# A change to a kernel

A Trainium2 kernel in Tile. Each change is traced through the code before it is run; then its result is given, and at the end why.

## The reference

~~~python
import math
import jax, jax.numpy as jnp
from jax import lax
import numpy as np
D_MODEL = 1024
BATCH = 1
SEQ = 2048
DEPTH = 1
CHUNK = 64
Q_BLOCK = 128
SB_HEADS = 16
SB_HEAD_DIM = 64
SB_WIDTH = SB_HEADS * SB_HEAD_DIM
CV_WIDTH = D_MODEL
CV_KERNEL = 31
LN_EPS = 1e-5
DEEPNORM_ALPHA = (2.0 * DEPTH) ** 0.25
DEEPNORM_BETA = (8.0 * DEPTH) ** -0.25
SPLIT_SIZES = (SB_WIDTH, SB_WIDTH, SB_WIDTH, SB_WIDTH, CV_WIDTH, CV_WIDTH, CV_WIDTH, D_MODEL, D_MODEL)
IN_WIDTH = sum(SPLIT_SIZES)
SPLIT_POINTS = tuple(int(i) for i in np.cumsum(SPLIT_SIZES)[:-1])
kernel_name = "stickbreak_conformer_gated_hybrid"
def _layer_norm(x, g, b):
    xf = x.astype(jnp.float32)
    mu = jnp.mean(xf, axis=-1, keepdims=True)
    var = jnp.mean(jnp.square(xf - mu), axis=-1, keepdims=True)
    y = (xf - mu) * lax.rsqrt(var + LN_EPS) * g.astype(jnp.float32) + b.astype(jnp.float32)
    return y.astype(x.dtype)
def _stick_breaking_attention(q, k, v):
    seq = q.shape[1]
    scale = 1.0 / math.sqrt(q.shape[-1])
    qf = q.astype(jnp.float32) * scale
    kf = k.astype(jnp.float32)
    vf = v.astype(jnp.float32)
    outs = []
    for start in range(0, seq, Q_BLOCK):
        end = start + Q_BLOCK
        logits = jnp.einsum('bqhd,bkhd->bhqk', qf[:, start:end], kf[:, :end])
        t_idx = start + jnp.arange(Q_BLOCK)[:, None]
        s_idx = jnp.arange(end)[None, :]
        mask = s_idx < t_idx
        log_not_beta = jnp.where(mask, jax.nn.log_sigmoid(-logits), 0.0)
        later = lax.cumsum(log_not_beta, axis=3, reverse=True) - log_not_beta
        weights = jnp.where(mask, jnp.exp(jax.nn.log_sigmoid(logits) + later), 0.0)
        outs.append(jnp.einsum('bhqk,bkhd->bqhd', weights, vf[:, :end]))
    return jnp.concatenate(outs, axis=1).astype(q.dtype)
def _causal_depthwise_conv(u, w, b):
    kw = w.shape[0]
    y = lax.conv_general_dilated(
        u, w[:, None, :].astype(u.dtype), window_strides=(1,), padding=[(kw - 1, 0)],
        dimension_numbers=('NWC', 'WIO', 'NWC'), feature_group_count=u.shape[-1])
    return y + b.astype(u.dtype)
def _hybrid_layer(x, w_in, w_sb_proj, conv_w, conv_b, conv_ln_g, conv_ln_b,
                  w_cv_proj, w_out, ln_g, ln_b):
    bsz, seq, _ = x.shape
    h = x @ w_in
    q, k, v, z_sb, c_val, c_gate, z_cv, g_sb, g_cv = jnp.split(h, SPLIT_POINTS, axis=-1)
    to_heads = lambda t: t.reshape(bsz, seq, SB_HEADS, SB_HEAD_DIM)
    o_sb = _stick_breaking_attention(to_heads(q), to_heads(k), to_heads(v)).reshape(bsz, seq, SB_WIDTH)
    y_sb = (o_sb * jax.nn.silu(z_sb)) @ w_sb_proj
    u = c_val * jax.nn.sigmoid(c_gate)
    u = _causal_depthwise_conv(u, conv_w, conv_b)
    u = jax.nn.silu(_layer_norm(u, conv_ln_g, conv_ln_b))
    y_cv = (u * jax.nn.silu(z_cv)) @ w_cv_proj
    merged = jax.nn.sigmoid(g_sb) * y_sb + jax.nn.sigmoid(g_cv) * y_cv
    return _layer_norm(DEEPNORM_ALPHA * x + merged @ w_out, ln_g, ln_b)
def setup_inputs(seed: int = 0) -> dict:
    key = jax.random.key(seed)
    ks = jax.random.split(key, 14)
    n = lambda kk, shape: jax.random.normal(kk, shape, dtype=jnp.float32)
    x = n(ks[0], (BATCH, SEQ, D_MODEL))
    ln_in_g = 1.0 + 0.02 * n(ks[1], (D_MODEL,))
    ln_in_b = 0.02 * n(ks[2], (D_MODEL,))
    w_in = n(ks[3], (DEPTH, D_MODEL, IN_WIDTH)) * D_MODEL ** -0.5
    w_sb_proj = n(ks[4], (DEPTH, SB_WIDTH, D_MODEL)) * (SB_WIDTH ** -0.5) * DEEPNORM_BETA
    conv_w = n(ks[5], (DEPTH, CV_KERNEL, CV_WIDTH)) * CV_KERNEL ** -0.5
    conv_b = 0.02 * n(ks[6], (DEPTH, CV_WIDTH))
    conv_ln_g = 1.0 + 0.02 * n(ks[7], (DEPTH, CV_WIDTH))
    conv_ln_b = 0.02 * n(ks[8], (DEPTH, CV_WIDTH))
    w_cv_proj = n(ks[9], (DEPTH, CV_WIDTH, D_MODEL)) * (CV_WIDTH ** -0.5) * DEEPNORM_BETA
    w_out = n(ks[10], (DEPTH, D_MODEL, D_MODEL)) * (D_MODEL ** -0.5) * DEEPNORM_BETA
    ln_post_g = 1.0 + 0.02 * n(ks[11], (DEPTH, D_MODEL))
    ln_post_b = 0.02 * n(ks[12], (DEPTH, D_MODEL))
    return {"x": x, "ln_in_g": ln_in_g, "ln_in_b": ln_in_b, "w_in": w_in,
            "w_sb_proj": w_sb_proj, "conv_w": conv_w, "conv_b": conv_b,
            "conv_ln_g": conv_ln_g, "conv_ln_b": conv_ln_b, "w_cv_proj": w_cv_proj,
            "w_out": w_out, "ln_post_g": ln_post_g, "ln_post_b": ln_post_b}
def reference(x, ln_in_g, ln_in_b, w_in, w_sb_proj, conv_w, conv_b, conv_ln_g, conv_ln_b,
              w_cv_proj, w_out, ln_post_g, ln_post_b):
    h = _layer_norm(x, ln_in_g, ln_in_b)
    for l in range(DEPTH):
        h = _hybrid_layer(h, w_in[l], w_sb_proj[l], conv_w[l], conv_b[l], conv_ln_g[l],
                          conv_ln_b[l], w_cv_proj[l], w_out[l], ln_post_g[l], ln_post_b[l])
    return h
_first_inputs = setup_inputs
def setup_inputs(seed=0):
    import zlib
    import numpy as np
    out = dict(_first_inputs(seed))
    spreads = {}
    factors = {'ln_in_b': 2.759,
     'conv_b': 8.0,
     'conv_ln_g': 8.0,
     'conv_ln_b': 8.0,
     'ln_post_g': 2.829,
     'ln_post_b': 2.887}
    for name, (base, spread) in spreads.items():
        noise = np.random.default_rng([zlib.crc32(name.encode()), seed]).standard_normal(out[name].shape)
        drawn = base * np.exp(spread * noise) if base else spread * noise
        out[name] = __import__('jax').numpy.asarray(drawn.astype(out[name].dtype))
    for name, factor in factors.items():
        out[name] = (out[name] * factor).astype(out[name].dtype)
    return out
_narrow_inputs = setup_inputs
def setup_inputs(seed=0):
    out = dict(_narrow_inputs(seed))
    wider = {'conv_ln_g': 6.74, 'conv_ln_b': 7.01, 'ln_post_g': 3.18, 'ln_post_b': 3.18}
    for name, times in wider.items():
        mean = out[name].mean()
        out[name] = (mean + times * (out[name] - mean)).astype(out[name].dtype)
    return out
_drawn_inputs = setup_inputs
def setup_inputs(seed=0):
    import zlib
    import numpy as np
    out = dict(_drawn_inputs(seed))
    spreads = {}
    factors = {}
    for name, (base, spread) in spreads.items():
        noise = np.random.default_rng([zlib.crc32(name.encode()), seed]).standard_normal(out[name].shape)
        drawn = base * np.exp(spread * noise) if base else spread * noise
        out[name] = __import__('jax').numpy.asarray(drawn.astype(out[name].dtype))
    for name, factor in factors.items():
        out[name] = (out[name] * factor).astype(out[name].dtype)
    return out
~~~

## The kernel

This version passes the check below.

~~~python
from contextlib import ExitStack
import concourse.bass as bass
import concourse.tile as tile
from concourse import mybir
from concourse.masks import make_identity
from concourse._compat import with_exitstack
F32 = mybir.dt.float32
F32R = mybir.dt.float32r
AF = mybir.ActivationFunctionType
ALU = mybir.AluOpType
P = 128
S = 2048
D = 1024
KB = D // P
CH = 512
NCH = S // CH
HALF = 1024
NPAIR = 8
KW = 31
EPS = 1e-5
ALPHA = 2.0 ** 0.25
QS = 0.125
LOW = 10_000_000
NBW = 4
LEAD = 5.0
QW = 256
COL_Q, COL_K, COL_V, COL_Z, COL_CV, COL_CG, COL_ZC, COL_GS, COL_GC = [i * D for i in range(9)]
@with_exitstack
def layer_kernel(ctx: ExitStack, tc, x, w_in, w_sb, w_cv, w_out, vecs, cw, rows, out):
    nc = tc.nc
    PS = bass.MemoryType.PSUM
    ctx.enter_context(tc.manual_schedule(engines={mybir.EngineType.PE}))
    const = ctx.enter_context(tc.tile_pool(name="const", bufs=1))
    ident = const.tile([P, P], F32, name="ident")
    make_identity(nc, ident)
    ones = const.tile([P, P], F32, name="ones")
    nc.gpsimd.memset(ones, 1.0 / D)
    vec = const.tile([P, 5, KB], F32, name="vec")
    nc.sync.dma_start(out=vec, in_=vecs)
    g_in, b_in, c_b, c_g, c_lb = (vec[:, i, :] for i in range(5))
    cwt = const.tile([P, KB, KW], F32, name="cwt")
    nc.sync.dma_start(out=cwt, in_=cw)
    csum = const.tile([P, KB, (KW + 1) // 2], F32, name="csum")
    nc.vector.tensor_copy(out=csum, in_=cwt[:, :, KW - 1::-2])
    nc.vector.tensor_tensor(out=csum[:, :, :KW // 2], in0=csum[:, :, :KW // 2], in1=cwt[:, :, KW - 2::-2], op=ALU.add)
    mhalf = const.tile([P, 1], F32, name="mhalf")
    nc.gpsimd.memset(mhalf, -0.5)
    mrs = const.tile([P, S // P, 2], F32, name="mrs")
    def dram(shape, dt, name):
        return tc.dram_tile(shape, dt, name=name)
    def dma(dst, src):
        nc.sync.dma_start(out=dst.bitcast(F32) if dst.dtype == F32R else dst,
                          in_=src.bitcast(F32) if src.dtype == F32R else src)
    CM = [(c, m) for c in range(NCH) for m in range(KB)]
    asb = {(c, m): dram([P, CH], F32, f"asb{c}_{m}") for c, m in CM}
    acv = {(c, m): dram([P, CH], F32, f"acv{c}_{m}") for c, m in CM}
    mdr = {(c, m): dram([P, CH], F32, f"mdr{c}_{m}") for c, m in CM}
    pdr = {(c, m): dram([P, CH], F32, f"pdr{c}_{m}") for c, m in CM}
    qdr = {(c, m): dram([2, P, CH], F32R, f"qdr{c}_{m}") for c, m in CM}
    kdr = {(c, m): dram([2, P, CH], F32R, f"kdr{c}_{m}") for c, m in CM}
    vdr = {(c, m, a): dram([P, 4, P], F32R, f"vdr{c}_{m}_{a}") for c, m in CM for a in (0, 1)}
    gat = {(c, m, e): dram([P, CH], F32, f"gat{c}_{m}{e}") for c, m in CM for e in ("s", "c", "z", "b", "u")}
    xdr = {(c, e): dram([P, KB, CH], F32R, f"xdr{c}_{e}") for c in (2, 3) for e in (0, 1)}
    ydr = {(h, m): dram([P, 2, HALF // 2], F32, f"ydr{h}_{m}") for h in (0, 1) for m in range(KB)}
    ydq = {(h, m): dram([P, 2, HALF // 2], F32, f"ydq{h}_{m}") for h in (0, 1) for m in range(KB)}
    def split(src, hi, lo):
        nc.scalar.activation(hi, src, AF.Copy)
        nc.vector.tensor_tensor(out=lo, in0=src, in1=hi.bitcast(F32), op=ALU.subtract)
    def rsqrt_eps(dst, var, n):
        nc.gpsimd.tensor_scalar(out=dst, in0=var, scalar1=EPS, scalar2=None, op0=ALU.add)
        nc.gpsimd.tensor_tensor(out=dst, in0=dst, in1=mhalf.to_broadcast([P, n]), op=ALU.pow)
    xa = ctx.enter_context(tc.tile_pool(name="xa", bufs=2))
    wp = ctx.enter_context(tc.tile_pool(name="wp", bufs=2))
    sg_p = ctx.enter_context(tc.tile_pool(name="sg", bufs=2))
    cv_p = ctx.enter_context(tc.tile_pool(name="cv", bufs=1))
    sm = ctx.enter_context(tc.tile_pool(name="sm", bufs=4))
    mm_p = ctx.enter_context(tc.tile_pool(name="mmp", bufs=2, space=PS))
    tp_p = ctx.enter_context(tc.tile_pool(name="tpp", bufs=2, space=PS))
    def st(dt=F32):
        return sg_p.tile([P, CH], dt, name="st", tag="st", bufs=6)
    def tpt():
        return tp_p.tile([P, CH], F32, name="tp")
    def load_w(src, col):
        hi = wp.tile([P, KB, P], F32R, name="whi", bufs=2)
        lo = wp.tile([P, KB, P], F32R, name="wlo", bufs=2)
        for g in range(2):
            ks = slice(g * 4, g * 4 + 4)
            raw = wp.tile([P, 4, P], F32, name="wraw", bufs=2)
            nc.sync.dma_start(out=raw, in_=src.rearrange("(kb p) n -> p kb n", p=P)[:, ks, col:col + P])
            split(raw, hi[:, ks], lo[:, ks])
        return hi, lo
    class Fill:
        def __init__(self):
            self.pieces = []
            self.blocks = []
            self.later = []
        def add(self, cost, fn):
            self.pieces.append((cost, fn))
            for e in self.later:
                e[0] -= 1
            due = [e[1] for e in self.later if e[0] <= 0]
            self.later = [e for e in self.later if e[0] > 0]
            self.pieces += due
        def delay(self, n, cost, fn):
            self.later.append([n, (cost, fn)])
        def parts(self, src, col, xs, use):
            b = {"src": (src, col)}
            me = len(self.blocks)
            self.blocks.append(b)
            def weights(n):
                if n < len(self.blocks) and "w" not in self.blocks[n]:
                    self.blocks[n]["w"] = load_w(*self.blocks[n]["src"])
            def chunk(c, acts):
                box = {}
                def piece(g):
                    if g == 0:
                        weights(me)
                        box["ps"] = mm_p.tile([P, CH], F32, name="mm")
                    if g == 2:
                        weights(me + 1)
                    wh, wl = b["w"]
                    xh, xl = acts()
                    for kb in (2 * g, 2 * g + 1):
                        for n, (l, r) in enumerate(((wh, xh), (wh, xl), (wl, xh))):
                            nc.tensor.matmul(box["ps"], lhsT=l[:, kb], rhs=r[:, kb], start=(kb == 0 and n == 0),
                                             stop=(kb == KB - 1 and n == 2))
                    if g == 3:
                        with tc.high_priority(offset=500):
                            use(c, box["ps"])
                return [(1.3, lambda g=g: piece(g)) for g in range(4)]
            return [chunk(c, acts) for c, acts in xs]
        def extend(self, pieces):
            for p_ in pieces:
                self.add(*p_)
        def block(self, src, col, xs, use, after=None):
            for (c, _), p_ in zip(xs, self.parts(src, col, xs, use)):
                self.extend(p_)
                if after:
                    after(self, c)
        def pair(self, one, two, between=()):
            (a0, a1), (b0, b1) = self.parts(*one), self.parts(*two)
            for k, p_ in enumerate(between):
                self.delay(1 + k, *p_)
            self.extend(a0 + b0)
            assert not between or not self.later
            self.extend(b1 + a1)
    xt = {}
    def half(h):
        return (2 * h + 1, 2 * h)
    def xs(h):
        return [(c, lambda c=c: xt[c]) for c in half(h)]
    def prep(c):
        rows_ = []
        def load():
            for j in range(4):
                rb = c * 4 + j
                bs = sm.tile([P, 2, 6], F32, name="bs")
                xr = [kv.tile([P, CH], F32, name="xr", tag="k2" if j < 2 else "v2", bufs=8) for _ in range(2)]
                for q in range(2):
                    nc.sync.dma_start(out=xr[q], in_=x[rb * P:(rb + 1) * P, q * CH:(q + 1) * CH])
                    nc.vector.bn_stats(out=bs[:, q], in_=xr[q])
                nc.vector.bn_aggr(out=mrs[:, rb], in_=bs)
                rsqrt_eps(mrs[:, rb, 1:2], mrs[:, rb, 1:2], 1)
                for q in range(2):
                    nc.vector.tensor_scalar(out=xr[q], in0=xr[q], scalar1=mrs[:, rb, 0:1], scalar2=mrs[:, rb, 1:2],
                                            op0=ALU.subtract, op1=ALU.mult)
                rows_.append(xr)
        def turn(kb):
            if kb == 0:
                xt[c] = (xa.tile([P, KB, CH], F32R, name="xh"), xa.tile([P, KB, CH], F32R, name="xl"))
            xh, xl = xt[c]
            tp = tpt()
            for j in range(4):
                nc.tensor.transpose(out=tp[:, j * P:(j + 1) * P],
                                    in_=rows_[j][kb // 4][:, kb % 4 * P:(kb % 4 + 1) * P], identity=ident)
            f = st()
            nc.scalar.activation(f, tp, AF.Identity, scale=g_in[:, kb:kb + 1], bias=b_in[:, kb:kb + 1])
            split(f, xh[:, kb], xl[:, kb])
            if c >= 2 and kb == KB - 1:
                dma(xdr[c, 0], xh)
                dma(xdr[c, 1], xl)
        return load, [(0.44, lambda kb=kb: turn(kb)) for kb in range(KB)]
    def reprep(c):
        xt[c] = (xa.tile([P, KB, CH], F32R, name="xh"), xa.tile([P, KB, CH], F32R, name="xl"))
        for e in range(2):
            dma(xt[c][e], xdr[c, e])
    def use_qk(dr, i):
        def use(c, ps):
            hi, lo = st(F32R), st(F32R)
            split(ps, hi, lo)
            dma(dr[c, i][0], hi)
            dma(dr[c, i][1], lo)
        return use
    def block_v(F, i, h):
        vs = {}
        def use(c, ps):
            vs[c] = st()
            nc.scalar.activation(vs[c], ps, AF.Copy)
        def turn(c):
            tp = tpt()
            for j in range(4):
                nc.tensor.transpose(out=tp[:, j * P:(j + 1) * P], in_=vs[c][:, j * P:(j + 1) * P], identity=ident)
            for a in range(2):
                t = st(F32R)
                tv = t.rearrange("p (b e d) -> p b e d", b=4, e=2)
                split(tp.rearrange("p (b e d) -> p b e d", b=4, e=2)[:, :, a], tv[:, :, a], tv[:, :, 1 - a])
                dma(vdr[c, i, a], tv.rearrange("p b e d -> p b (e d)"))
        F.block(w_in, COL_V + i * P, xs(h), use, after=lambda F, c: F.delay(3, 0.44, lambda: turn(c)))
    def silu_to(i, e):
        def use(c, ps):
            s = st()
            nc.scalar.activation(s, ps, AF.Sigmoid)
            nc.vector.tensor_tensor(out=s, in0=ps, in1=s, op=ALU.mult)
            dma(gat[c, i, e], s)
        return use
    def sig_to(i, e):
        def use(c, ps):
            s = st()
            nc.scalar.activation(s, ps, AF.Sigmoid)
            dma(gat[c, i, e], s)
        return use
    def even_odd(t):
        return t.rearrange("p (e n) -> p n e", e=2)
    def block_u(F, m, h):
        sg = {}
        def use_g(c, ps):
            sg[c] = sg_p.tile([P, CH], F32, name="gt", bufs=2)
            nc.scalar.activation(sg[c], ps, AF.Sigmoid)
        def use_v(c, ps):
            u = st()
            nc.vector.tensor_tensor(out=even_odd(u), in0=ps, in1=sg[c], op=ALU.mult)
            dma(gat[c, m, "u"], u)
            if c == 2 * h:
                slow.extend(conv(m, h))
        F.block(w_in, COL_CG + m * P, xs(h), use_g)
        F.block(w_in, COL_CV + m * P, xs(h), use_v)
    H0, H1 = (KW + 1) // 2, KW // 2
    HN = HALF // 2
    def conv(m, h):
        n = HN + H1
        def load():
            u = cv_p.tile([P, 2, HN + H0], F32, name="cu")
            for q in range(2):
                dma(u[:, :, q * 256:(q + 1) * 256], gat[2 * h + q, m, "u"].rearrange("p (e n) -> p e n", e=2))
            if h == 1:
                nc.gpsimd.memset(u[:, :, HN:HN + H1], 0.0)
            else:
                dma(u[:, :, HN:HN + H1], gat[2, m, "u"].rearrange("p (e n) -> p e n", e=2)[:, :, :H1])
            return u
        def run():
            u = load()
            for _ in range(4):
                yield
            d0 = cv_p.tile([P, n], F32, name="cd")
            y = cv_p.tile([P, 2, HN], F32, name="cy")
            u0, u1, y0, y1 = u[:, 0], u[:, 1], y[:, 0], y[:, 1]
            nc.vector.tensor_scalar(out=y1, in0=u1[:, :HN], scalar1=csum[:, m, 0:1], scalar2=c_b[:, m:m + 1],
                                    op0=ALU.mult, op1=ALU.add)
            yield
            def tap(dst, src, j, t, first):
                nc.vector.scalar_tensor_tensor(out=dst, in0=src[:, j:j + HN], scalar=t, in1=first, op0=ALU.mult, op1=ALU.add)
            for j in range(1, H0):
                tap(y1, u1, j, csum[:, m, j:j + 1], y1)
                yield
            nc.vector.tensor_tensor(out=d0, in0=u0[:, :n], in1=u1[:, :n], op=ALU.subtract)
            yield
            nc.vector.tensor_tensor(out=u1[:, :n - 1], in0=u0[:, 1:n], in1=u1[:, :n - 1], op=ALU.subtract)
            yield
            for j in range(H0):
                tap(y0, d0, j, cwt[:, m, KW - 1 - 2 * j:KW - 2 * j], y0 if j else y1)
                yield
            for j in range(H1):
                tap(y1, u1, j, cwt[:, m, KW - 2 - 2 * j:KW - 1 - 2 * j], y1)
                yield
            dma(ydr[h, m], y)
        return [run()]
    def conv_ln(c):
        nb = CH // P
        sums = []
        box = {}
        hs = slice(c % 2 * 256, c % 2 * 256 + 256)
        h = c // 2
        def add_sums(n, src):
            if len(sums) == n:
                sums.append(sg_p.tile([P, CH], F32, name="sum", bufs=1))
                nc.vector.tensor_copy(out=sums[n], in_=src)
            else:
                nc.vector.tensor_tensor(out=sums[n], in0=src, in1=sums[n], op=ALU.add)
        def copied(ps):
            dst = sg_p.tile([P, CH], F32, name="mu", bufs=1)
            nc.scalar.activation(dst, ps, AF.Copy)
            return dst
        def s1(m):
            y = st()
            dma(y.rearrange("p (e n) -> p e n", e=2), ydr[h, m][:, :, hs])
            add_sums(0, y)
        def s2(m):
            y = st()
            dma(y.rearrange("p (e n) -> p e n", e=2), ydr[h, m][:, :, hs])
            nc.vector.tensor_tensor(out=y, in0=y, in1=box["mu"], op=ALU.subtract)
            dma(ydq[h, m][:, :, hs], y.rearrange("p (e n) -> p e n", e=2))
            nc.scalar.activation(y, y, AF.Square)
            add_sums(1, y)
        def m1():
            ps = tpt()
            nc.tensor.matmul(ps, lhsT=ones, rhs=sums[0], start=True, stop=True)
            box["mu"] = copied(ps)
        def m2():
            ps = tpt()
            for b in range(nb):
                nc.tensor.matmul(ps[:, b:b + 1], lhsT=sums[1][:, b * P:(b + 1) * P], rhs=ones[:, 0:1], start=True, stop=True)
            v = sm.tile([P, nb], F32, name="var", bufs=2)
            nc.vector.tensor_copy(out=v, in_=ps[:, :nb])
            rsqrt_eps(v, v, nb)
            box["v"] = v
        def m3():
            ps = tpt()
            for b in range(nb):
                rb = sm.tile([P, P], F32, name="rb", bufs=1)
                nc.vector.tensor_copy(out=rb, in_=box["v"][:, b:b + 1].to_broadcast([P, P]))
                nc.tensor.matmul(ps[:, b * P:(b + 1) * P], lhsT=rb, rhs=ident, start=True, stop=True)
            box["rs"] = copied(ps)
        def s3(m):
            y, s, z = st(), st(), st()
            dma(y.rearrange("p (e n) -> p e n", e=2), ydq[h, m][:, :, hs])
            dma(z, gat[c, m, "z"])
            nc.vector.tensor_tensor(out=y, in0=y, in1=box["rs"], op=ALU.mult)
            nc.scalar.activation(s, y, AF.Sigmoid, scale=c_g[:, m:m + 1], bias=c_lb[:, m:m + 1])
            nc.scalar.activation(y, y, AF.Identity, scale=c_g[:, m:m + 1], bias=c_lb[:, m:m + 1])
            nc.vector.tensor_tensor(out=y, in0=y, in1=s, op=ALU.mult)
            nc.vector.tensor_tensor(out=z, in0=even_odd(y), in1=z, op=ALU.mult)
            dma(acv[c, m], z)
        wait = [lambda: None] * 2
        return ([(lambda m=m: s1(m)) for m in range(KB)] + wait + [m1] + [(lambda m=m: s2(m)) for m in range(KB)] + wait + [m2]
                + wait + [m3] + [(lambda m=m: s3(m)) for m in range(KB)])
    def attention(at, kv, lg_p, pv_p):
        dd = at.tile([P, HALF + 1], F32, name="dd", bufs=1)
        nc.gpsimd.memset(dd, 0.0)
        nc.vector.tensor_copy(out=dd[:, 1:129], in_=ident)
        zero = at.tile([P, 1], F32, name="zero", bufs=1)
        nc.gpsimd.memset(zero, 0.0)
        og = {}
        def head(i, a, h):
            k2, v2, qd, ql = {}, {}, {}, {}
            chunks = half(h)
            def load():
                for c in chunks:
                    qs = slice(a * 64, a * 64 + 64)
                    qd[c] = kv.tile([P, CH], F32R, name="qd", bufs=4)
                    for e in range(2):
                        dma(qd[c][e * 64:e * 64 + 64], qdr[c, i][0][qs])
                    ql[c] = kv.tile([64, CH], F32R, name="ql", bufs=4)
                    dma(ql[c], qdr[c, i][1][qs])
                for c in ([1, 0, 2, 3] if h == 0 else [3, 2]):
                    k2[c] = kv.tile([P, CH], F32R, name="k2", bufs=8)
                    for e in range(2):
                        dma(k2[c][e * 64:e * 64 + 64], kdr[c, i][e][qs])
                    v2[c] = kv.tile([P, 4, P], F32R, name="v2", bufs=8)
                    dma(v2[c], vdr[c, i, a])
            po = {}
            steps = []
            for qc in (2 * chunks[0] + 1, 2 * chunks[0], 2 * chunks[1] + 1, 2 * chunks[1]):
                r0 = qc * QW
                pieces = [(r0, HALF), (HALF, S)] if h == 0 else [(r0, S)]
                prev = {}
                for pi, (lo, hi) in enumerate(pieces):
                    steps.append(make_step(i, a, qc, lo, hi, pi == 0, pi == len(pieces) - 1, k2, v2, qd, ql, po, prev,
                                           load if not steps else None))
            return steps
        def make_step(i, a, qc, lo, hi, diag, last, k2, v2, qd, ql, po, prev, load):
            c, q = qc // 2, qc % 2
            hs = slice(a * 64, a * 64 + 64)
            ls = slice(64 - a * 64, 128 - a * 64)
            tiles = {}
            items_l = []
            for j in range(2):
                s0 = lo + (j * P if diag else 0)
                segs = []
                s = s0
                while s < hi:
                    e = min(hi, (s // CH + 1) * CH)
                    segs.append((s, e))
                    s = e
                for n, (s, e) in enumerate(segs):
                    def fn(j=j, s0=s0, s=s, e=e, first=(n == 0), end=(n == len(segs) - 1)):
                        if load and first and j == 0:
                            load()
                        if first:
                            nb = at.tile([P, HALF + 1], F32, name="nb", bufs=NBW)
                            be = at.tile([P, HALF], F32, name="be", bufs=2)
                            tiles[j] = nb, be
                            if diag:
                                nc.gpsimd.memset(nb[:, 0:1], 0.0)
                            else:
                                nc.gpsimd.tensor_copy(out=nb[:, 0:1], in_=prev[j])
                        nb, be = tiles[j]
                        w = e - s
                        kc, ko = s // CH, s % CH
                        js = slice(q * QW + j * P, q * QW + (j + 1) * P)
                        lg = lg_p.tile([P, CH], F32, name="lg")
                        nc.tensor.matmul(lg[:, :w], lhsT=qd[c][:, js], rhs=k2[kc][:, ko:ko + w], start=True, stop=False)
                        nc.tensor.matmul(lg[:, :w], lhsT=ql[c][:, js], rhs=k2[kc][0:64, ko:ko + w], start=False, stop=True)
                        o = s - s0
                        nc.scalar.activation(nb[:, 1 + o:1 + o + w], lg[:, :w], AF.Sigmoid, scale=-QS)
                        nc.scalar.activation(be[:, o:o + w], lg[:, :w], AF.Sigmoid, scale=QS)
                        if end:
                            w = hi - s0
                            n = w if last else w + 1
                            nc.vector.tensor_tensor_scan(
                                out=nb[:, :n], data0=nb[:, :n], data1=dd[:, :n] if diag else zero.to_broadcast([P, n]),
                                initial=1.0, op0=ALU.mult, op1=ALU.add)
                            if not last:
                                prev[j] = nb[:, w:w + 1]
                            nc.vector.tensor_tensor(out=nb[:, :w], in0=nb[:, :w], in1=be[:, :w], op=ALU.mult)
                    items_l.append((0.43 * (e - s) / CH, fn))
            items_t = []
            nt = (hi - lo) // 256
            for t in range(nt):
                box = {}
                def turn(t=t, box=box):
                    tp = tpt()
                    at_ = 0
                    box["mm"] = []
                    for sb in (1, 0):
                        off = t * 256 + sb * P
                        o0 = at_
                        for j in range(2):
                            if diag and j * P > off:
                                continue
                            so = off - (j * P if diag else 0)
                            nc.tensor.transpose(out=tp[:, at_:at_ + P], in_=tiles[j][0][:, so:so + P], identity=ident)
                            at_ += P
                        box["mm"].append((lo + off, o0, at_ - o0))
                    th = at.tile([P, CH], F32R, name="th", bufs=2)
                    tl = at.tile([P, CH], F32R, name="tl", bufs=2)
                    with tc.high_priority(offset=500):
                        split(tp[:, :at_], th[:, :at_], tl[:, :at_])
                    box["t"] = th, tl
                def pv(t=t, box=box):
                    if c not in po:
                        po[c] = pv_p.tile([P, CH], F32, name="pv")
                    o = po[c][:, q * QW:(q + 1) * QW]
                    for n, (s, o0, w) in enumerate(box["mm"]):
                        lv = v2[s // CH][:, (s % CH) // P]
                        for e, tt in enumerate(box["t"]):
                            nc.tensor.matmul(o[:, :w], lhsT=lv, rhs=tt[:, o0:o0 + w],
                                             start=(diag and t == 0 and n == 0 and e == 0),
                                             stop=(last and t == nt - 1 and n == 1 and e == 1))
                    if last and t == nt - 1 and q == 0:
                        with tc.high_priority(offset=500):
                            done(i, a, c, po.pop(c), hs, ls)
                items_t.append(((0.33 if diag and t == 0 else 0.44, turn), (0.33 if diag and t == 0 else 0.44, pv)))
            return items_l, items_t
        def done(i, a, c, ps, hs, ls):
            s = st()
            if a == 0:
                og[i, c] = sg_p.tile([P, CH], F32, name="og", bufs=2)
            g = og[i, c]
            nc.scalar.activation(s[hs], ps[ls], AF.Copy)
            nc.vector.tensor_tensor(out=g[hs], in0=ps[hs], in1=s[hs], op=ALU.add)
            if a == 1:
                z = st()
                dma(z, gat[c, i, "b"])
                nc.vector.tensor_tensor(out=g, in0=g, in1=z, op=ALU.mult)
                dma(asb[c, i], g)
        return head
    def weave_attention(steps):
        ls = []
        pos = 0
        for n, (li, ti) in enumerate(steps):
            for k, it in enumerate(li):
                ls.append((pos + k * len(ti) / len(li) - LEAD, n, it))
            pos += len(ti)
        outl, np_ = [], 0
        queue = []
        pos = 0
        tile_of = []
        for n, (li, ti) in enumerate(steps):
            for t, (turn, pv) in enumerate(ti):
                while np_ < len(ls):
                    p, m, it = ls[np_]
                    if not (m <= n or (p <= pos and 2 * (m + 1) <= 2 * n + NBW)):
                        break
                    outl.append((n, m, it))
                    np_ += 1
                if len(queue) == 2:
                    outl.append((n, n, queue.pop(0)))
                outl.append((n, n, turn))
                queue.append(pv)
                pos += 1
        return outl + [(n, n, it) for it in queue]
    acts = {}
    def load_acts(key, src, c):
        def load(m):
            if m == 0:
                acts[key] = xa.tile([P, KB, CH], F32R, name="xh"), xa.tile([P, KB, CH], F32R, name="xl")
            hi, lo = acts[key]
            raw = st()
            dma(raw, src[c, m])
            split(raw, hi[:, m], lo[:, m])
        return [lambda m=m: load(m) for m in range(KB)]
    def branch(F, n, c):
        def use_s(m):
            def use(c, ps):
                g = st()
                dma(g, gat[c, m, "s"])
                nc.vector.tensor_tensor(out=g, in0=ps, in1=g, op=ALU.mult)
                dma(pdr[c, m], g)
            return use
        def use_c(m):
            def use(c, ps):
                g, a = st(), st()
                dma(g, gat[c, m, "c"])
                dma(a, pdr[c, m])
                nc.vector.tensor_tensor(out=g, in0=ps, in1=g, op=ALU.mult)
                nc.vector.tensor_tensor(out=g, in0=g, in1=a, op=ALU.add)
                dma(mdr[c, m], g)
            return use
        for m in range(KB):
            F.block(w_sb if n == "s" else w_cv, m * P, [(c, lambda: acts[n, c])], (use_s if n == "s" else use_c)(m))
    srcs = {"s": asb, "c": acv, "m": mdr}
    output_ = []
    def units(F, us, after):
        for k, (n, c) in enumerate(us):
            if k == 0 and after:
                for l in load_acts((n, c), srcs[n], c):
                    F.add(0, l)
            nxt = us[k + 1] if k + 1 < len(us) else after
            if nxt:
                for m, l in enumerate(load_acts(nxt, srcs[nxt[0]], nxt[1])):
                    F.delay(1 + 3 * m, 0, l)
            if n == "m":
                output_[0](F, c)
            else:
                branch(F, n, c)
    def fill_qkv(F, h, i, between=()):
        one = (w_in, COL_K + i * P, xs(h), use_qk(kdr, i))
        two = (w_in, COL_Q + i * P, xs(h), use_qk(qdr, i))
        if between:
            F.pair(one, two, between)
        else:
            F.block(*one)
            F.block(*two)
        block_v(F, i, h)
        F.delay(9, 0, lambda: ready.__setitem__((h, i), True))
    ready = {}
    slow = []
    F = Fill()
    n_done = [0]
    def slow_step():
        with tc.high_priority(offset=-800):
            while slow and next(slow[0], slow) is slow:
                slow.pop(0)
    def emit_fill(to):
        while n_done[0] < min(to, len(F.pieces)):
            cost, fn = F.pieces[n_done[0]]
            fn()
            n_done[0] += 1
            if cost > 1:
                slow_step()
    with ExitStack() as s2:
        kv = s2.enter_context(tc.tile_pool(name="kv", bufs=2))
        at = s2.enter_context(tc.tile_pool(name="at", bufs=2))
        lg_p = s2.enter_context(tc.tile_pool(name="lgp", bufs=2, space=PS))
        pv_p = s2.enter_context(tc.tile_pool(name="pvp", bufs=2, space=PS))
        head = attention(at, kv, lg_p, pv_p)
        blocks = {"z": (COL_Z, "b"), "c": (COL_ZC, "z"), "g": (COL_GS, "s"), "h": (COL_GC, "c")}
        def args(h, e, m):
            col, dst = blocks[e]
            return w_in, col + m * P, xs(h), (silu_to if e in "zc" else sig_to)(m, dst)
        def other(h, e, m):
            if e == "u":
                block_u(F, m, h)
            else:
                F.block(*args(h, e, m))
        steps, spans = [], []
        norm = conv_ln(3) + conv_ln(2)
        for h in (1, 0):
            (load1, turn1), (load0, turn0) = prep(2 * h + 1), prep(2 * h)
            F.pieces.insert(max(0, len(F.pieces) - 24), (0, load1))
            if h:
                F.add(0, load0)
            F.extend(turn1)
            if not h:
                F.add(0, load0)
            fill_qkv(F, h, 0, turn0)
            begin = len(F.pieces) + (6 if h else 0)
            if spans:
                spans.append((spans[-1][1], begin))
            others = [(e, m) for m in range(KB) for e in ("uch" if h else "ucgh")]
            for i in range(NPAIR):
                if i + 1 < NPAIR:
                    fill_qkv(F, h, i + 1)
                if h and i == NPAIR - 1:
                    F.pair(args(h, "z", i), args(h, *others.pop()))
                else:
                    other(h, "z", i)
                for _ in range(3 if h else 4):
                    if not others:
                        break
                    other(h, *others.pop(0))
                    if h == 0 and i >= 1:
                        for q in range(4):
                            if norm:
                                F.delay(1 + 2 * q, 0.1, norm.pop(0))
            end = len(F.pieces)
            if h == 0:
                F.add(0, lambda: [reprep(c) for c in half(1)])
                for m in range(KB):
                    other(1, "g", m)
                units(F, [("s", 3), ("s", 2), ("c", 3), ("c", 2)], ("s", 1))
                end = len(F.pieces) - 40
            np_ = NPAIR - 1 if h else NPAIR
            spans += [(begin + (end - begin) * i // np_, begin + (end - begin) * (i + 1) // np_) for i in range(np_)]
            for i in range(NPAIR):
                for a in range(2):
                    steps += [((0 if h else NPAIR) + i, st_) for st_ in head(i, a, h)]
        pair_of = [p_ for p_, _ in steps]
        items = weave_attention([st_ for _, st_ in steps])
        work = {}
        for n, _, (cost, _) in items:
            work[pair_of[n]] = work.get(pair_of[n], 0) + cost
        seen = {}
        at_fill = 0
        for n, own, (cost, fn) in items:
            p_ = pair_of[n]
            lo, hi = spans[p_]
            k = seen.get(p_, 0)
            seen[p_] = k + cost
            at_fill = max(at_fill, lo + int((hi - lo) * k / work[p_]))
            emit_fill(at_fill)
            o_ = pair_of[own]
            while (1 - o_ // NPAIR, o_ % NPAIR) not in ready:
                at_fill = n_done[0] + 1
                emit_fill(at_fill)
            fn()
    with ExitStack() as s2:
        cp = s2.enter_context(tc.tile_pool(name="cp", bufs=1))
        mo_p = s2.enter_context(tc.tile_pool(name="mo", bufs=4, space=PS))
        bc = cp.tile([P, 4, D], F32, name="bc")
        woh = cp.tile([P, KB, D], F32R, name="woh")
        wol = cp.tile([P, KB, D], F32R, name="wol")
        def load_out(kb):
            raw = cv_p.tile([P, 2 * (HN + H0)], F32, name="raw", tag="cu")[:, :D]
            nc.sync.dma_start(out=raw, in_=w_out[kb * P:(kb + 1) * P, :])
            split(raw, woh[:, kb], wol[:, kb])
        def load_rows():
            nc.sync.dma_start(out=bc, in_=rows.unsqueeze(0).to_broadcast([P, 4, D]))
            for q in range(2):
                nc.scalar.activation(bc[:, q], bc[:, q], AF.Copy, scale=ALPHA)
        F.delay(50, 0, load_rows)
        for kb in range(KB):
            F.delay(9 + 5 * kb, 0, lambda kb=kb: load_out(kb))
        def output(F, c):
            def unit(j, z, q, g, box):
                def fn():
                    rb = c * 4 + j
                    mh, ml = acts["m", c]
                    js = slice(j * P, (j + 1) * P)
                    if q == 0 and g == 0:
                        z.append(cv_p.tile([P, D], F32, name="z", tag="cy") if j % 2 else cp.tile([P, D], F32, name="z"))
                        nc.sync.dma_start(out=z[0], in_=x[rb * P:(rb + 1) * P, :])
                        nc.vector.tensor_scalar(out=z[0], in0=z[0], scalar1=mrs[:, rb, 0:1], scalar2=mrs[:, rb, 1:2],
                                                op0=ALU.subtract, op1=ALU.mult)
                        nc.vector.tensor_tensor(out=z[0], in0=z[0], in1=bc[:, 0], op=ALU.mult)
                        nc.vector.tensor_tensor(out=z[0], in0=z[0], in1=bc[:, 1], op=ALU.add)
                    if g == 0:
                        box["ps"] = mo_p.tile([P, CH], F32, name="mo")
                    ps = box["ps"]
                    qs = slice(q * CH, (q + 1) * CH)
                    for kb in (2 * g, 2 * g + 1):
                        for n, (a, b) in enumerate(((mh, woh), (mh, wol), (ml, woh))):
                            nc.tensor.matmul(ps, lhsT=a[:, kb, js], rhs=b[:, kb, qs], start=(kb == 0 and n == 0),
                                             stop=(kb == KB - 1 and n == 2))
                    if g < 3:
                        return
                    zs = z[0][:, qs]
                    nc.vector.tensor_tensor(out=zs, in0=ps, in1=zs, op=ALU.add)
                    if q == 0:
                        z.append(sm.tile([P, 2, 6], F32, name="bs"))
                    nc.vector.bn_stats(out=z[1][:, q], in_=zs)
                    if q == 1:
                        finish(rb, *z)
                return fn
            def finish(rb, z, bs):
                mv = sm.tile([P, 2], F32, name="mv")
                nc.vector.bn_aggr(out=mv, in_=bs)
                rsqrt_eps(mv[:, 1:2], mv[:, 1:2], 1)
                nc.vector.tensor_scalar(out=z, in0=z, scalar1=mv[:, 0:1], scalar2=mv[:, 1:2],
                                        op0=ALU.subtract, op1=ALU.mult)
                nc.vector.tensor_tensor(out=z, in0=z, in1=bc[:, 2], op=ALU.mult)
                nc.vector.tensor_tensor(out=z, in0=z, in1=bc[:, 3], op=ALU.add)
                nc.sync.dma_start(out=out[rb * P:(rb + 1) * P, :], in_=z)
            for j in range(4):
                z = []
                for q in range(2):
                    box = {}
                    for g in range(4):
                        F.add(1.3, unit(j, z, q, g, box))
        output_.append(output)
        norm = conv_ln(1) + conv_ln(0)
        for k in range(len(norm)):
            F.delay(4 + 4 * k // 3, 0.1, norm[k])
        units(F, [("s", 1), ("s", 0), ("m", 3), ("m", 2), ("c", 1), ("c", 0), ("m", 1), ("m", 0)], None)
        emit_fill(len(F.pieces))
def kernel(**inputs):
    import numpy as np
    import concourse.bacc as bacc
    from concourse.bass_utils import run_bass_kernel_spmd
    def chan(v):
        return v.reshape(KB, P).T
    a = {n: np.asarray(v) for n, v in inputs.items()}
    ins = {
        "x": a["x"][0, ::-1],
        "w_in": a["w_in"][0],
        "w_sb": a["w_sb_proj"][0],
        "w_cv": a["w_cv_proj"][0],
        "w_out": a["w_out"][0],
        "vecs": np.stack([chan(a["ln_in_g"]), chan(a["ln_in_b"]), chan(a["conv_b"][0]), chan(a["conv_ln_g"][0]),
                          chan(a["conv_ln_b"][0])], axis=1),
        "cw": a["conv_w"][0].T.reshape(KB, P, KW).transpose(1, 0, 2),
        "rows": np.stack([a["ln_in_g"], a["ln_in_b"], a["ln_post_g"][0], a["ln_post_b"][0]]),
    }
    ins = {n: np.ascontiguousarray(v) for n, v in ins.items()}
    nc = bacc.Bacc("TRN2", target_bir_lowering=False, num_devices=1)
    args = [nc.dram_tensor(f"in_{n}", v.shape, mybir.dt.from_np(v.dtype), kind="ExternalInput").ap() for n, v in ins.items()]
    args.append(nc.dram_tensor("out_0", (S, D), F32, kind="ExternalOutput").ap())
    with tile.TileContext(nc) as tc:
        layer_kernel(tc, *args)
    r = run_bass_kernel_spmd(nc, [{f"in_{n}": v for n, v in ins.items()}], core_ids=[0])
    return np.ascontiguousarray(r.results[0]["out_0"][::-1])[None]
~~~

## The check

Each version is built for the chip and then run in the instruction-level simulator with its race detector on. The run must end, and the outputs must be finite and agree with the reference within bounds. A version can fail by a data race, a semaphore race, a deadlock, NaN or inf, wrong values, a read of memory that it has not written, or a refusal by the build. The simulator fills memory that was never written with NaN and refuses most reads of bytes that still belong to an earlier tile. Tile gives a tile its slot at its first write; tiles of one tag take their slots in the order in which the code first writes them, while other ready work may be reordered; a deadlock over slots is found when the kernel is built.

## Change 1, to the kernel above

~~~diff
--- before.py
+++ after.py
@@ -235,6 +235,7 @@
         F.block(w_in, COL_CG + m * P, xs(h), use_g)
         F.block(w_in, COL_CV + m * P, xs(h), use_v)
     H0, H1 = (KW + 1) // 2, KW // 2
+    ysum = {}
     HN = HALF // 2
     def conv(m, h):
         n = HN + H1
@@ -273,52 +274,50 @@
                 tap(y1, u1, j, cwt[:, m, KW - 2 - 2 * j:KW - 1 - 2 * j], y1)
                 yield
             dma(ydr[h, m], y)
+            if m == 0:
+                ysum[h] = cv_p.tile([P, 2, HN], F32, name="ys")
+                nc.vector.tensor_copy(out=ysum[h], in_=y)
+            else:
+                nc.vector.tensor_tensor(out=ysum[h], in0=ysum[h], in1=y, op=ALU.add)
         return [run()]
     def conv_ln(c):
         nb = CH // P
-        sums = []
         box = {}
         hs = slice(c % 2 * 256, c % 2 * 256 + 256)
         h = c // 2
-        def add_sums(n, src):
-            if len(sums) == n:
-                sums.append(sg_p.tile([P, CH], F32, name="sum", bufs=1))
-                nc.vector.tensor_copy(out=sums[n], in_=src)
-            else:
-                nc.vector.tensor_tensor(out=sums[n], in0=src, in1=sums[n], op=ALU.add)
         def copied(ps):
             dst = sg_p.tile([P, CH], F32, name="mu", bufs=1)
             nc.scalar.activation(dst, ps, AF.Copy)
             return dst
-        def s1(m):
-            y = st()
-            dma(y.rearrange("p (e n) -> p e n", e=2), ydr[h, m][:, :, hs])
-            add_sums(0, y)
         def s2(m):
             y = st()
             dma(y.rearrange("p (e n) -> p e n", e=2), ydr[h, m][:, :, hs])
             nc.vector.tensor_tensor(out=y, in0=y, in1=box["mu"], op=ALU.subtract)
             dma(ydq[h, m][:, :, hs], y.rearrange("p (e n) -> p e n", e=2))
             nc.scalar.activation(y, y, AF.Square)
-            add_sums(1, y)
+            if m == 0:
+                box["sq"] = sg_p.tile([P, CH], F32, name="sum", bufs=1)
+                nc.vector.tensor_copy(out=box["sq"], in_=y)
+            else:
+                nc.vector.tensor_tensor(out=box["sq"], in0=box["sq"], in1=y, op=ALU.add)
         def m1():
             ps = tpt()
-            nc.tensor.matmul(ps, lhsT=ones, rhs=sums[0], start=True, stop=True)
+            nc.tensor.matmul(ps, lhsT=ones, rhs=ysum[h][:, :, hs], start=True, stop=True)
             box["mu"] = copied(ps)
         def m2():
             ps = tpt()
             for b in range(nb):
-                nc.tensor.matmul(ps[:, b:b + 1], lhsT=sums[1][:, b * P:(b + 1) * P], rhs=ones[:, 0:1], start=True, stop=True)
+                nc.tensor.matmul(ps[:, b:b + 1], lhsT=box["sq"][:, b * P:(b + 1) * P], rhs=ones[:, 0:1], start=True, stop=True)
             v = sm.tile([P, nb], F32, name="var", bufs=2)
             nc.vector.tensor_copy(out=v, in_=ps[:, :nb])
             rsqrt_eps(v, v, nb)
             box["v"] = v
         def m3():
             ps = tpt()
+            rb = st()
+            nc.vector.tensor_copy(out=rb.rearrange("p (b r) -> p b r", b=nb), in_=box["v"].unsqueeze(2).to_broadcast([P, nb, P]))
             for b in range(nb):
-                rb = sm.tile([P, P], F32, name="rb", bufs=1)
-                nc.vector.tensor_copy(out=rb, in_=box["v"][:, b:b + 1].to_broadcast([P, P]))
-                nc.tensor.matmul(ps[:, b * P:(b + 1) * P], lhsT=rb, rhs=ident, start=True, stop=True)
+                nc.tensor.matmul(ps[:, b * P:(b + 1) * P], lhsT=rb[:, b * P:(b + 1) * P], rhs=ident, start=True, stop=True)
             box["rs"] = copied(ps)
         def s3(m):
             y, s, z = st(), st(), st()
@@ -330,16 +329,15 @@
             nc.vector.tensor_tensor(out=y, in0=y, in1=s, op=ALU.mult)
             nc.vector.tensor_tensor(out=z, in0=even_odd(y), in1=z, op=ALU.mult)
             dma(acv[c, m], z)
-        wait = [lambda: None] * 2
-        return ([(lambda m=m: s1(m)) for m in range(KB)] + wait + [m1] + [(lambda m=m: s2(m)) for m in range(KB)] + wait + [m2]
-                + wait + [m3] + [(lambda m=m: s3(m)) for m in range(KB)])
+        wait = [lambda: None] * 3
+        return ([m1] + wait + [(lambda m=m: s2(m)) for m in range(KB)] + wait + [m2] + wait + [m3]
+                + [(lambda m=m: s3(m)) for m in range(KB)])
     def attention(at, kv, lg_p, pv_p):
         dd = at.tile([P, HALF + 1], F32, name="dd", bufs=1)
         nc.gpsimd.memset(dd, 0.0)
         nc.vector.tensor_copy(out=dd[:, 1:129], in_=ident)
         zero = at.tile([P, 1], F32, name="zero", bufs=1)
         nc.gpsimd.memset(zero, 0.0)
-        og = {}
         def head(i, a, h):
             k2, v2, qd, ql = {}, {}, {}, {}
             chunks = half(h)
@@ -452,17 +450,12 @@
                 items_t.append(((0.33 if diag and t == 0 else 0.44, turn), (0.33 if diag and t == 0 else 0.44, pv)))
             return items_l, items_t
         def done(i, a, c, ps, hs, ls):
-            s = st()
-            if a == 0:
-                og[i, c] = sg_p.tile([P, CH], F32, name="og", bufs=2)
-            g = og[i, c]
+            s, g, z = st(), st(), st()
             nc.scalar.activation(s[hs], ps[ls], AF.Copy)
+            dma(z[hs], gat[c, i, "b"][hs])
             nc.vector.tensor_tensor(out=g[hs], in0=ps[hs], in1=s[hs], op=ALU.add)
-            if a == 1:
-                z = st()
-                dma(z, gat[c, i, "b"])
-                nc.vector.tensor_tensor(out=g, in0=g, in1=z, op=ALU.mult)
-                dma(asb[c, i], g)
+            nc.vector.tensor_tensor(out=g[hs], in0=g[hs], in1=z[hs], op=ALU.mult)
+            dma(asb[c, i][hs], g[hs])
         return head
     def weave_attention(steps):
         ls = []
@@ -599,7 +592,7 @@
                     if not others:
                         break
                     other(h, *others.pop(0))
-                    if h == 0 and i >= 1:
+                    if h == 0 and i >= 2:
                         for q in range(4):
                             if norm:
                                 F.delay(1 + 2 * q, 0.1, norm.pop(0))
@@ -650,7 +643,7 @@
                 nc.scalar.activation(bc[:, q], bc[:, q], AF.Copy, scale=ALPHA)
         F.delay(50, 0, load_rows)
         for kb in range(KB):
-            F.delay(9 + 5 * kb, 0, lambda kb=kb: load_out(kb))
+            F.delay(6 + 7 * kb, 0, lambda kb=kb: load_out(kb))
         def output(F, c):
             def unit(j, z, q, g, box):
                 def fn():
@@ -700,7 +693,7 @@
         output_.append(output)
         norm = conv_ln(1) + conv_ln(0)
         for k in range(len(norm)):
-            F.delay(4 + 4 * k // 3, 0.1, norm[k])
+            F.delay(8 + 2 * k, 0.1, norm[k])
         units(F, [("s", 1), ("s", 0), ("m", 3), ("m", 2), ("c", 1), ("c", 0), ("m", 1), ("m", 0)], None)
         emit_fill(len(F.pieces))
 def kernel(**inputs):
~~~

### Trace

1. The diff, hunk by hunk.
- `ysum = {}` is a new dictionary keyed by h.
- `conv`: a new tile "ys" [128, 2, 512] F32 in `cv_p` (bufs=1, 4096 B per partition). It is copied from y at m=0 and added to afterwards.
- `conv_ln`: `s1` and `add_sums` go. `box["sq"]` keeps the tag "sum". `m1` reads `ysum[h][:, :, hs]`, and `m3` takes one `st()` tile for rb. The list becomes 1+3+8+3+1+3+1+8 = 28 entries.
- `og` goes. `done` takes three `st()` tiles, reads `gat[c, i, "b"][hs]` for both a=0 and a=1, and writes `asb[c, i][hs]`.
- The norm pieces start at `i >= 2`. `load_out` delays become 6+7kb, and the second norm delays become 8+2k.

2. Does `m1` for c=3 come after the last add into `ysum[1]`? A conv yields 4+1+15+1+1+16+15 = 53 times, one yield per piece of cost 1.3. `conv(7,1)` enters `slow` at the end of u in i=7 and starts about 5 steps late. The pieces that follow are c 8, pair 16, V 8, K/Q/V of pair 1 24, and z 8. It therefore ends inside z of h=0, i=0. `m1` comes at i=2, so the read is traced after the adds.

3. Does the single "ys" slot lock up? `conv(0,0)` starts after u of i=0 and ends 53 pieces later (24+24+5), inside z of i=1. Its `tensor_copy` into `ysum[0]` is traced there. The reads of `ysum[1]` by `m1` come later: c=3 at i=2, and c=2 as norm entry 28 at i=3. The copy must wait for those two matmuls. Meanwhile it holds y ("cy"), so `conv(1,0)` stalls. The PE order up to `m1` of c=2 needs `ydr[1, m]`, `st` tiles and attention tiles, none of which comes from a conv of h=0. Other DVE and DMA work may pass the stalled copy. There is no cycle.

4. `m1` operands: rhs is [128, 2, 256] in SBUF and the output is [128, 512] fp32, one 2 KiB bank. Both have 512 columns, and column e*256+n agrees with the layout `"p (e n) -> p e n"` of y in `s2`. In `m3`, rb is [128, 512] seen as [128, 4, 128], and each `lhsT` slice holds one variance column broadcast over 128. The values match the removed loop.

5. Second norm: entry 27 comes at delay 62, while loads of ("c",1) start after 96 adds. Entry 55 comes at 118, before loads of ("c",0) at about 129. `load_out` for kb=7 comes at 55 and `load_rows` at 50, both before the first "m" unit at 64. These hold.

6. In `done`, partitions are respected: `g[hs]`, `z[hs]` and `s[hs]` start in one quadrant, the unwritten half is never read, and a=0 and a=1 together fill `asb`. The moved read is `dma(z[hs], gat[c, i, "b"][hs])` at a=0. Who writes `gat[3, 0, "b"]`, and has that happened by the first `done`? The writer is `silu_to(0, "b")` in `other(1, "z", 0)`.

7. Position of the writer. Let L be `len(F.pieces)` after `fill_qkv(F, 1, 0, turn0)`, so `begin = L + 6`. Then `fill_qkv(F, 1, 1)` adds 24 matmul pieces, the pending V turn of chunk 2, the pending ready marker, and the V turn of chunk 3. That is 27 pieces, L to L+26. The z block adds three pieces (L+27 to L+29), the delayed V turn (L+30), then the fourth piece of chunk 3 at L+31. `use` runs only in that piece, so `emit_fill` must reach L+32.

8. Span of pair 0. For i=0..6, each trip adds 24+3+8+16+8+8 = 67 pieces, 469 in all. Trip i=7 adds 16+16+8 = 40, and 2 were pending, giving 511. `end - begin` = 505, and a seventh is 72.

9. Weave, first trips (h=1). Steps 0 to 3 are qc = 7, 6, 5, 4, with 1, 2, 3, 4 turn/pv pairs.
- n=0: logits of steps 0 and 1, then turn.
- n=1: four logits of step 2, turn, then pv(0), turn.
- n=2, t=0: three logits of step 3, pv(1,0), turn. At t=1: the last logit of step 3, then pv(1,1).
- pv(1,1) has `last`, t = nt-1 and q = 0, so it calls `done(0, 0, 3, ...)`.

10. Cost seen before that item: logits 0.3225+0.7525+1.1825+1.6125 = 3.87; turns 0.33+0.33+0.44+0.33 = 1.43; pvs 0.66. The sum is 5.96. The pair's work is 7.74+0.32+15.84-0.88 = 23.02. The fraction is 0.259, and int(72*0.259) = 18, so `at_fill` = L+24. The `ready` loop asks only for pair (1, 0), whose marker lies near L+10, and adds nothing here.

11. So `emit_fill(L+24)` has run when `done(0, 0, 3)` is traced, and the gate piece L+31 has not. The DMA reads `gat[3, 0, "b"]` with no earlier writer in the program. Dependencies come from access history, so the later write can only be ordered after this read. The removed `if a == 1` put the first read half a pair later, at about fraction 0.76 or offset 54, past the required 26. That margin left with the condition.

12. Space: "ys" adds 4 KiB. "og" (2 x 2 KiB) and the 512 B "rb" leave, so the total falls.

13. Ranking: the DRAM read before its only write is fixed by trace order, hence certain on every schedule. It touches memory never written, which holds NaN, and would carry that NaN through `g` into `asb` if the read itself were let through. The stalled "ys" copy costs only time. The forecast is a failure by a read of unwritten memory, with NaN as the next most likely label.

Verdict before the run: it reads memory that it has not written, or goes out of bounds (chance of passing: 6 in 100).

### Result

The version produced NaN or inf.

~~~text
NonfiniteError: gat3_0b_458 has 32768 nan elements, 100%
~~~

## Trying a fix

Step 11 found it: `gat3_0b` is `gat[3, 0, "b"]`, and 32768 elements, 100%, are the 64 x 512 of `[hs]` that `done(0, 0, 3)` reads before gate piece L+31. The repair queues each z block before `fill_qkv(F, h, i + 1)`, keeping the half writes.

~~~diff
--- before.py
+++ after.py
@@ -583,10 +583,10 @@
             others = [(e, m) for m in range(KB) for e in ("uch" if h else "ucgh")]
             for i in range(NPAIR):
-                if i + 1 < NPAIR:
-                    fill_qkv(F, h, i + 1)
                 if h and i == NPAIR - 1:
                     F.pair(args(h, "z", i), args(h, *others.pop()))
                 else:
                     other(h, "z", i)
+                if i + 1 < NPAIR:
+                    fill_qkv(F, h, i + 1)
                 for _ in range(3 if h else 4):
                     if not others:
~~~

For chunk 3 of pair 0 the gate piece moves from L+31 to L+4, and for chunk 2 to L+8, so `emit_fill(L+24)` writes the first half's source before it is read. Later trips start before their pairs' spans in both halves. Space and piece counts stay the same; K, Q and V of the next pair come eight matmul pieces later, which the `ready` loop covers. The stalled "ys" copy is the main remaining risk. Chance of passing: 82 in 100.

The patched version passed the check.

The run confirms that the reordered version, with "ys" and the new `m3` operand, passes this check; the patched version was not run on a chip. The patch cures the fault: the writer is now traced before the half reads, so Tile can order them. It keeps every line of change 1 and gives up only the earlier place of the next pair's K, Q and V blocks. Restoring `if a == 1` around the gate read would also do, but the a=0 half must then be kept until the a=1 call, as the joined `og` tile did.

## Why change 1 failed

A DRAM read must be traced after the write that it needs, because Tile builds its dependencies from the access history in trace order. The rule comes from the code and Tile's tracking. Before the change, `if a == 1` placed the first read at offset 55 past `begin`, where 26 suffices. A chip would be harmed too: half of that gate would be stale DRAM bytes.

The trace in hindsight. The cause was forecast rightly; the check reported it as NaN, which step 13 ranked second behind a refused read of unwritten memory. Steps 7 to 11 decided it, and L+31, 505, 72, 23.02, 5.96 and L+24 all recount.

Step 11 has a slip: "at about fraction 0.76 or offset 54". The a=1 read comes 11.79 of cost later, at 17.75 of 23.02, so 0.771 and offset 55. The margin over 26 stands.

The result settles that the simulator reports this DRAM read by its values. The patched version keeps "ys", the new `m3` operand and the new delays, so the doubts of steps 3 to 5 close for this check.

To carry over. When a change makes an interleaved consumer read a tile earlier, such as at a=0 instead of a=1, or moves the tile's writer later, count the trace position of the write that the read needs against the position of that read.
